# A change to a kernel

A Trainium2 kernel in raw Bass. Each change is traced through the code before it is run; then its result is given, and at the end why.

## The inputs

From the reference program:

~~~python
D_MODEL = 1024
BATCH = 1
SEQ = 256
DEPTH = 2
N_EVEN = (DEPTH + 1) // 2
N_ODD = DEPTH // 2
EPS = 1e-6
GDN_HEADS = D_MODEL // 256
GDN_DK = 128
GDN_DV = 128
GDN_CONV = 4
GDN_CHUNK = 64
SB_HEADS = D_MODEL // 128
SB_DH = 64
SB_BLOCK = 128
RET_HEADS = D_MODEL // 256
RET_DK = 256
RET_DV = 512
RET_CHUNK = 128
ROPE_BASE = 10000.0
FFN_HIDDEN = ((8 * D_MODEL // 3 + 255) // 256) * 256
GDN_QK = GDN_HEADS * GDN_DK
GDN_VW = GDN_HEADS * GDN_DV
SB_W = SB_HEADS * SB_DH
HYB_SPLITS = (GDN_QK, GDN_QK, GDN_VW, GDN_VW, GDN_HEADS, GDN_HEADS, SB_W, SB_W, SB_W)
HYB_IN = sum(HYB_SPLITS)
CONV_CH = 2 * GDN_QK + GDN_VW
MIX_W = GDN_VW + SB_W
RET_QK = RET_HEADS * RET_DK
RET_VW = RET_HEADS * RET_DV
RET_SPLITS = (RET_QK, RET_QK, RET_VW, RET_VW)
RET_IN = sum(RET_SPLITS)
MIX_WIDTH = D_MODEL
LRU_WIDTH = MIX_WIDTH // 2
LRU_BLOCKS = 8
LRU_BLOCK_DIM = LRU_WIDTH // LRU_BLOCKS
CONV_WIDTH = 4
LRU_C = 8.0
N_HEADS = 8
HEAD_DIM = (MIX_WIDTH - LRU_WIDTH) // N_HEADS
def setup_inputs(seed=0):
    out = dict(first_inputs(seed))
    for name, value in second_inputs(seed + 1).items():
        if name != "x":
            out[name + "_2"] = value
    return out
def setup_inputs(seed=0):
    import zlib
    import numpy as np
    out = dict(_drawn_inputs(seed))
    spreads = {}
    factors = {'sb_q_norm': 4.908,
     'sb_k_norm': 5.047,
     'lru_ba_2': 24.877,
     'lru_bx_2': 8.0,
     'cmp_pos_k_2': 33.556,
     'cmpk_b1_2': 50.342,
     'cmpk_b2_2': 64.0,
     'cmp_pos_v_2': 4.536,
     'cmpv_b1_2': 6.725,
     'cmpv_b2_2': 4.46,
     'gn_lru_g_2': 5.456,
     'gn_nsa_g_2': 5.116}
    for name, (base, spread) in spreads.items():
        noise = np.random.default_rng([zlib.crc32(name.encode()), seed]).standard_normal(out[name].shape)
        drawn = base * np.exp(spread * noise) if base else spread * noise
        out[name] = __import__('jax').numpy.asarray(drawn.astype(out[name].dtype))
    for name, factor in factors.items():
        out[name] = (out[name] * factor).astype(out[name].dtype)
    return out
~~~

## The kernel

This version passes the check below. Parts that the changes do not touch are left out, as marked.

~~~python
from contextlib import ExitStack
import numpy as np
import concourse.bass as bass
from concourse import mybir
F32 = mybir.dt.float32
F32R = mybir.dt.float32r
U32 = mybir.dt.uint32
ALU = mybir.AluOpType
AF = mybir.ActivationFunctionType
AX = mybir.AxisListType
P = 128
T = 256
D = 1024
KD = D // P
# ... lines 15 to 23 left out
NEXP = 128
# ... lines 25 to 29 left out
def _place(table, items):
    at = 0
# ... lines 32 to 52 left out
        self.handle, self.value, self.at, self.known = handle, 0, {}, False
    def up(self, name=None):
        self.value += 1
        if name is not None:
            self.mark(name)
        return self.handle, 1
# ... lines 59 to 61 left out
        self.at[name] = self.value
# ... lines 63 to 72 left out
    def then_inc(self, *a):
        return self
# ... lines 75 to 117 left out
    def get(self, n, shape=None):
        for s in self.spans:
            if s[1] - s[0] >= n:
                v = self.buf[:, s[0]:s[0] + n]
                s[0] += n
                if shape:
                    names = "abcd"[:len(shape)]
                    v = v.rearrange(f"p ({' '.join(names)}) -> p {' '.join(names)}", **dict(zip(names, shape)))
                return v
        raise MemoryError(f"{n} words: {self.spans}")
# ... lines 128 to 132 left out
def bc(v, shape):
    return v.to_broadcast(list(shape))
def quarter(i):
    return slice(i * 128, (i + 1) * 128)
def heads4(v):
    return v.rearrange("p (h t) -> p h t", h=4)
def program(nc, dr, out):
# ... lines 140 to 142 left out
    at = [nc.sbuf_base + (-nc.sbuf_base) % 32]
    def place(name, words, dt=F32, offset=None):
        if offset is None:
            offset = at[0]
            at[0] += 4 * words + (-4 * words) % 32
        return nc.alloc_sbuf_tensor_at(name, [P, words], dt, offset=offset)[:, :]
    o_g = at[0]
    gmem = place("gmem", 32768)
    hid = place("hid_r", 2 * FM * 256, F32R, o_g).rearrange("p (s k t) -> p s k t", s=2, k=FM)
    oT = place("ot_r", 2 * 16 * 256, F32R, o_g).rearrange("p (s k t) -> p s k t", s=2, k=16)
    alr = place("al_r", 3200, F32R, o_g)
    o_cr = at[0]
    cr = place("cr", 1024, F32R)
    crf = place("crf", 1024, F32, o_cr)
# ... lines 157 to 166 stand in the diff
    xs = nc.dram_tensor("xs", [P, 2048], F32, kind="Internal").ap()
    gs = nc.dram_tensor("gs", [NEXP, P, 256], F32, kind="Internal").ap()
# ... lines 169 to 175 stand in the diff
        return PS[:, i, :] if k == 1 else PS[:, i:i + k, :]
    def top(i):
        return gmem[:, 32768 - 1024 * (i + 1):32768 - 1024 * i]
    def col(name, i=0, n=1):
# ... lines 180 to 226 left out
    X = Trio("main", sem)
    N = Trio("norm", sem)
    C = Trio("conv", sem)
    G = Trio("gdn", sem)
    K = Trio("stick", sem)
# ... lines 232 to 234 left out
    L = Trio("lru", sem)
    Q = Trio("route", sem)
    Z = Trio("spread", sem)
# ... lines 238 to 243 left out
    cmp_in, lru_in, att_in, ln1_in, sub_in, ln2_in, xs_out = (
        [sem(f"{n}{l}") for l in range(2)] for n in ("cmp_in", "lru_in", "att_in", "ln1_in", "sub_in", "ln2_in", "xs_out"))
    zeroed, kin_made = Signal(sem("zeroed")), Signal(sem("kin_made"))
    spilled = [sem(f"spilled{i}") for i in range(8)]
    back_in = [sem(f"back_in{i}") for i in range(8)]
    out_sem = sem("out_sem")
    M = Room(gmem, [(0, 32768 - 4096)])
# ... lines 251 to 280 left out
    M = Room(gmem, [(2 * FM * 256, 32768 - 10240)])
# ... lines 282 to 285 left out
    M = Room(gmem, [(0, 32768 - 10240)])
# ... lines 287 to 304 left out
    M = Room(gmem, [(0, 32768)])
# ... lines 306 to 337 left out
    my = gmem[:, 32768 - 2048:32768].rearrange("p (a n) -> p a n", a=2)
    l1g, l1b = crf, ohm
    M = Room(gmem, [(16384, 32768)])
# ... lines 341 to 365 stand in the diff
        return br, a, h0, nh, 128 * (a + 1), st + 1 == len(BANKS) or BANKS[st + 1][0:2] != (br, a)
    def order(s):
        bg = Weave()
# ... lines 369 to 521 left out
    def tensor_program(pe):
# ... lines 523 to 528 left out
        def mm(o, pairs, first=True, final=True, skip=False):
            for i, (a, b) in enumerate(pairs):
                ins = pe.matmul(o, a, b, start=first and i == 0, stop=final and i == len(pairs) - 1,
                                skip_group_check=skip)
            return ins
# ... lines 534 to 543 left out
        def col_unit(o, src):
            j, hi, lo = next_unit()
            hi, lo = (v.rearrange("p (k n) -> p k n", k=KD) for v in (hi, lo))
            mm3(o, [(hi[:, k, :], lo[:, k, :], src[:, 0, k, :], src[:, 1, k, :])
                    for k in range(KD)]).then_inc(*W.pe.up(j))
        def row_unit(banks, src, i, of, n, kn, ku):
            j, hi, lo = next_unit()
            hi, lo = (v.rearrange("p (k n) -> p k n", k=kn) for v in (hi, lo))
# ... lines 552 to 557 left out
        def out_unit(b, src, k, k0, of):
            j, hi, lo = next_unit()
# ... lines 560 to 572 left out
        def modulate(m, q):
            j, hi, lo = next_unit()
# ... lines 575 to 1007 left out
        def mix_out_a(l, n, i):
            if i == 0:
                claim(0, 1)
            pe.wait_ge(*L.dve["lo", l])
# ... lines 1012 to 1014 left out
        def lru_norm(l):
# ... lines 1016 to 1019 left out
            ins.then_inc(*L.pe.up(("ss", l)))
            drained[2] = L.dve["ss", l]
        def mix_sum_a(l, n):
            pass
        def nsa_turn(l, a):
# ... lines 1025 to 1028 left out
            drained[b] = N.dve[("on", l), "lo", a, 1]
        def mix_out(l, k):
            if k == 4:
                claim(2, 3, 4, 5)
                pe.wait_ge(*N.dve[("on", l), "lo", 0, 1])
# ... lines 1034 to 1036 left out
        def layer_norm(tag, src, g, b_, split):
            if split:
                for a in range(2):
                    pe.wait_ge(*N.dve[tag, "x", a])
                    for g_n in range(2):
# ... lines 1042 to 1044 left out
                        drained[b] = N.dve[tag, "lo", a, g_n]
        def peer_start(l):
            pe.wait_ge(*N.dve[("l1", l), "lo", 1, 1])
# ... lines 1048 to 1053 left out
        def peer_scores(l):
            pe.wait_ge(sub_in[l], 32)
            pe.wait_ge(*X.act["pq", l, 7])
            for a in range(2):
                for c4 in range(4):
                    b = 4 + c4
                    claim(b)
                    for j in range(4):
                        i = 4 * c4 + j
                        ins = mm(bank(b)[:, quarter(j)], [(pqT[:, i, quarter(a)], skT[:, i % 2, :])])
                    ins.then_inc(*X.pe.up(("ps", l, a, c4)))
                    drained[b] = X.act["ps", l, a, c4]
        def router(l, a):
# ... lines 1067 to 1069 left out
            pe.wait_ge(*Q.dve["slot", l, a])
            for j in range(3):
                ins = pe.transpose(bank(6)[:, quarter(j)], slot[:, j, :], ident)
            ins.then_inc(*Q.pe.up(("slot", l, a)))
            drained[6] = Q.dve["keep", l, a]
            yield
        def spread(l, a):
            pe.wait_ge(*Q.dve["keep", l, a])
            for i in range(33):
                if i < 32:
                    yield
                if i:
                    g = (i - 1) % 2
                    claim(4 + g)
# ... lines 1084 to 1090 stand in the diff
                        yield
        def peer_u(l, e):
            claim(e % 4)
            col_unit(bank(e % 4)[:, 0:256], xr)
            drained[e % 4] = X.act["gelu", l, e]
        def peer_turn(l):
            claim(0, 1, 2, 3)
        def peer_v(l, e):
            pe.wait_ge(*X.dve["c", l, e])
            c = e % 2
            j, hi, lo = next_unit()
            for a in range(2):
                for n in range(2):
                    v = slice(n * 512, (n + 1) * 512)
                    ins = mm3(bank(2 * a + n), [(ccr[:, c, 0, quarter(a)], ccr[:, c, 1, quarter(a)], hi[:, v], lo[:, v])],
# ... lines 1106 to 1124 left out
    def scalar_program(act):
        n_split = [0]
        def f(o, a, func, **k):
            return act.activation(o, a, func, **k)
        def split():
# ... lines 1130 to 1136 left out
            hi = halves_of(j)[0]
            *first, (a, b, c) = parts_of(j)
            for a_, b_, c_ in first:
                f(hi[:, a_:b_], raws[j % NRAW][:, a_:b_], AF.Identity, scale=c_)
            if c is None:
                f(hi[:, a:b], raws[j % NRAW][:, a:b], AF.Copy).then_inc(*W.act.up(j))
            else:
                f(hi[:, a:b], raws[j % NRAW][:, a:b], AF.Identity, scale=c).then_inc(*W.act.up(j))
        def done():
            return W.pe[n_split[0] - 3]
        def root(T_, name, v):
            act.wait_ge(*T_.dve[name, "var"])
            f(v, v, AF.Sqrt).then_inc(*T_.act.up((name, "root")))
        def softplus(T_, name, v, tmp):
# ... lines 1151 to 1153 left out
            f(a, a, AF.Exp, scale=-1.0).then_inc(*T_.act.up((name, "exp")))
            act.wait_ge(*T_.dve[name, "w"])
            f(q, w, AF.Ln).then_inc(*T_.act.up((name, "ln")))
        def hi_of(tag, dst, a, g, b):
            act.wait_ge(*N.pe[tag, "t", a, g])
            f(dst[:, 0, 4 * g:4 * g + 4, quarter(a)], bank(b).rearrange("p (k t) -> p k t", k=4),
              AF.Copy).then_inc(*N.act.up((tag, "hi", a, g)))
        def prologue():
            act.wait_ge(start_in, 48)
            f(cact, col("c", 0, 8), AF.Silu).then_inc(*X.act.up("cact"))
            act.wait_ge(*X.act.now)
            f(ch, cact, AF.Copy).then_inc(*X.act.up("ch"))
            split()
            split()
            softplus(L, "lam", lam8, lamt)
        def modulate(m, q):
            split()
        def ada_norm(tag):
            h = norms[tag][0]
            ss = small_v[:, 0:2]
# ... lines 1174 to 1176 left out
            for a in range(2):
                f(h[:, a, :], x[:, a, :], AF.Square, accum_out=ss[:, a:a + 1]).then_inc(*N.act.up((tag, "sq", a)))
            root(N, tag, ss)
# ... lines 1180 to 1209 left out
        def gdn():
            for i in range(4):
# ... lines 1212 to 1215 left out
                f(gsq[i].rearrange("p h t -> p (h t)"), qkv[c][:, 2 * j:2 * j + 2, :].rearrange("p a t -> p (a t)"),
                  AF.Square).then_inc(*G.act.up(("sq", i)))
                yield
                yield
                act.wait_ge(*G.dve["eps", i])
# ... lines 1221 to 1227 stand in the diff
            f(beta3, gab[:, :, 4:8], AF.Sigmoid).then_inc(*G.act.up("beta"))
            act.wait_ge(*G.dve["ekd"])
            f(ekd, ekd, AF.Exp).then_inc(*G.act.up("ekd"))
# ... lines 1231 to 1257 left out
                act.wait_ge(*G.pe["o", a])
                f(oab[:, a, 0:512], bank(5 + a), AF.Copy).then_inc(*G.act.up(("o", a)))
            yield
# ... lines 1261 to 1267 stand in the diff
            for lv in range(7):
                yield
                yield
# ... lines 1271 to 1277 left out
        def stick():
            sq, sk, _ = sqkv
            tmp = sk_aT.rearrange("p h t -> p (h t)")[:, 0:1024].rearrange("p (a n) -> p a n", a=2)
            for c in range(2):
                act.wait_ge(*X.act["sqkv", c, 1])
# ... lines 1283 to 1289 stand in the diff
                f(dst[:, :, 128:256], bank(3).rearrange("p (k t) -> p k t", k=4), AF.Copy).then_inc(*K.act.up(("t", c, 1)))
            yield
            for g0 in range(0, 8, 2):
                z = PS[:, 2:4, 0:384]
                act.wait_ge(*K.pe["z", g0])
                if g0:
                    act.wait_ge(*K.dve["sp", g0 - 2])
                f(sk_ta, z, AF.Abs).then_inc(*K.act.up())
                act.wait_ge(*K.act.now)
                f(sk_ta, sk_ta, AF.Exp, scale=-1.0).then_inc(*K.act.up())
                act.wait_ge(*K.act.now)
                f(sk_ta, sk_ta, AF.Ln, bias=1.0).then_inc(*K.act.up(("ln", g0)))
# ... lines 1302 to 1326 left out
        def ffn_in(l, m, i):
            split()
            if i:
                b = m % 3
                s_ = sg[:, m % 4, :]
# ... lines 1332 to 1334 left out
                f(s_, bank(b)[:, 0:256], AF.Silu).then_inc(*X.act.up(("silu", l, m)))
                act.wait_ge(*X.dve["gu", l, m])
                f(hid[:, 0, m, :], s_, AF.Copy).then_inc(*X.act.up(("hid", l, m)))
# ... lines 1338 to 1351 left out
        def ret_products():
            ss = small_v[:, 0:8]
            for hh in range(4):
                for a in range(2):
# ... lines 1356 to 1359 left out
                    f(rob[a][:, e], bank(b), AF.Square,
                      accum_out=ss[:, 4 * a + hh:4 * a + hh + 1]).then_inc(*R.act.up(("sq", hh, a)))
# ... lines 1362 to 1382 left out
        def mix_col(l, i):
# ... lines 1384 to 1389 left out
            for j in range(i - 3 if i == 15 else i - 1, i + 1):
                c = MIX_COLS[j]
                src = bank(j // 2 % 2)[:, 256 * (j % 2):256 * (j % 2) + 256]
                bias = col(f"bin{l}", c)
# ... lines 1394 to 1397 left out
                elif c < 12:
                    f(nqT[:, c - 8, :], src, AF.Identity, bias=qb8[:, 4 * l + c - 8:4 * l + c - 7],
                      scale=0.125).then_inc(*X.act.up(("col", l, j)))
# ... lines 1401 to 1406 left out
        def cmp_hidden(l):
            act.wait_ge(*S.pe["h", l, 1])
            for i in range(2):
# ... lines 1410 to 1412 left out
                else:
                    act.wait_ge(*zeroed[l, "hv"])
                    f(hv4[:, :, :, 0:15], bc(h.unsqueeze(2), [64, 2, 4, 15]), AF.Gelu_apprx_tanh,
                      bias=col(f"b1v{l}")[0:64]).then_inc(*S.act.up(("h", l, 1)))
# ... lines 1417 to 1421 left out
        def lru_decay(l):
            for j, (dst, bias) in enumerate(((ra, "ba"), (ri, "bx"))):
                act.wait_ge(*L.pe["r", l, j])
                for m in range(4):
                    f(dst[:, m, :], PS[:, 4 + 2 * j + m // 2, 256 * (m % 2):256 * (m % 2) + 256], AF.Sigmoid,
                      bias=col(f"{bias}{l}", m)).then_inc(*L.act.up(("r", l, j) if m == 3 else None))
# ... lines 1428 to 1440 left out
        def lru_y(l):
            act.wait_ge(*L.dve["y", l])
            f(xr[:, 0, 0:4, :], gl, AF.Copy).then_inc(*L.act.up(("hi", l)))
            f(ra, gl, AF.Square).then_inc(*L.act.up(("sq", l)))
# ... lines 1445 to 1457 left out
        def att_exp(l, st):
# ... lines 1459 to 1464 left out
            for i in range(nh):
                hh = h0 + i
                f(dst[:, i, :], src[:, i, :], AF.Exp, bias=nmx[:, br, a, hh:hh + 1],
# ... lines 1468 to 1480 left out
        def nsa_turn(l, a):
            act.wait_ge(*S.dve["sum", l, a])
            if a == 0:
                act.wait_ge(*S.act["ss", l, 1])
            f(nscr, onsa[:, a, :], AF.Square, accum_out=rn[:, 2 + a:3 + a]).then_inc(*S.act.up(("ss", l, a)))
            hi_of(("on", l), xr, a, 1, 4 - a)
            if a == 0:
                root(S, ("on", l), rn[:, 2:4])
        def mix_out(l, k):
            split()
        def layer_norm(tag, src, g, b_, split_):
            root(N, tag, small_v[:, 24:28].rearrange("p (a s) -> p a s", s=2)[:, :, 1])
# ... lines 1493 to 1510 left out
        def router(l, a):
# ... lines 1512 to 1514 left out
            gt = slot[:, 2, :].rearrange("p (h k) -> p h k", h=8)
# ... lines 1516 to 1519 left out
        def spread(l, a):
            act.wait_ge(*Q.dve["keep", l, a])
            for i in range(33):
                if i < 32:
                    g = i % 2
                    if i > 1:
                        act.wait_ge(*Z.pe[l, a, i - 2])
                    elif a:
# ... lines 1528 to 1536 stand in the diff
                    yield
        late = []
# ... lines 1539 to 1545 stand in the diff
                spill(l)
# ... lines 1547 to 1555 stand in the diff
            halve(l, 0)
        def halve(l, e):
            act.wait_ge(*X.dve["w", l, e])
            if e >= 2:
                act.wait_ge(*W.pe[base_v[l] + e - 2])
            f(ccr[:, e % 2, 0, :], gel[e % 8], AF.Copy).then_inc(*X.act.up(("c", l, e)))
# ... lines 1562 to 1581 left out
    def vector_program(dve):
        n_split = [0]
        def ts(o, a, s1, s2, op0, op1=None):
            if op1 is None:
                return dve.tensor_scalar(o, a, s1, None, op0)
            return dve.tensor_scalar(o, a, s1, s2, op0, op1)
        def tt(o, a, b, op):
            return dve.tensor_tensor(o, a, b, op)
        def stt(o, a, s, b, op0, op1):
            return dve.scalar_tensor_tensor(out=o, in0=a, scalar=s, in1=b, op0=op0, op1=op1)
        def own(T_):
            dve.wait_ge(*T_.dve.now)
        def split():
# ... lines 1595 to 1598 left out
            hi, lo = halves_of(j)
            dve.wait_ge(*W.act[j])
            *first, (a, b, c) = parts_of(j)
            for a_, b_, c_ in first:
                stt(lo[:, a_:b_], raws[j % NRAW][:, a_:b_], c_, hi[:, a_:b_].bitcast(F32), ALU.mult, ALU.subtract)
            if c is None:
                tt(lo[:, a:b], raws[j % NRAW][:, a:b], hi[:, a:b].bitcast(F32), ALU.subtract).then_inc(*W.dve.up(j))
            else:
                stt(lo[:, a:b], raws[j % NRAW][:, a:b], c, hi[:, a:b].bitcast(F32), ALU.mult,
                    ALU.subtract).then_inc(*W.dve.up(j))
        def done():
            return W.pe[n_split[0] - 3]
        def zero(v, shape=None):
            o = ones[:, 0:1]
            for _ in range(len(shape or ()) - 2):
                o = o.unsqueeze(2)
            return ts(v, bc(o, shape or [v.shape[0], v.shape[1]]), 0.0, None, ALU.mult)
        def root(T_, name, v, scale, eps):
            own(T_)
            ts(v, v, scale, eps, ALU.mult, ALU.add).then_inc(*T_.dve.up((name, "var")))
            dve.wait_ge(*T_.act[name, "root"])
            dve.reciprocal(v, v).then_inc(*T_.dve.up((name, "rstd")))
        def newton(T_, name, y, v, t):
            own(T_)
            dve.tensor_single_scalar(t.bitcast(U32), v.bitcast(U32), 1, ALU.logical_shift_right).then_inc(*T_.dve.up())
            own(T_)
            ts(y.bitcast(U32), t.bitcast(U32), -1.0, float(0x5f3759df), ALU.mult, ALU.add).then_inc(*T_.dve.up())
            for i in range(3):
# ... lines 1627 to 1629 left out
                stt(t, t, -0.5, v, ALU.mult, ALU.mult).then_inc(*T_.dve.up())
                own(T_)
                stt(y, t, 1.5, y, ALU.add, ALU.mult).then_inc(*T_.dve.up(name if i == 2 else None))
        def softplus(T_, name, v, tmp):
# ... lines 1634 to 1636 left out
            stt(a, v, -1.0, v, ALU.mult, ALU.max).then_inc(*T_.dve.up((name, "abs")))
            dve.wait_ge(*T_.act[name, "exp"])
            ts(w, a, 1.0, None, ALU.add).then_inc(*T_.dve.up((name, "w")))
            dve.wait_ge(*T_.act[name, "ln"])
            ts(w, w, -1.0, None, ALU.add).then_inc(*T_.dve.up())
# ... lines 1642 to 1660 left out
        def prologue():
# ... lines 1662 to 1668 left out
            for l in range(2):
                ts(lam8[:, 4 * l:4 * l + 4], col(f"lam{l}", 0, 4), -1.0, None, ALU.mult).then_inc(*L.dve.up())
                ts(qb8[:, 4 * l:4 * l + 4], col(f"bin{l}", 8, 4), 0.125, None, ALU.mult).then_inc(*L.dve.up())
            softplus(L, "lam", lam8, lamt)
            own(L)
            ts(lam8, lam8, -8.0, None, ALU.mult).then_inc(*L.dve.up("lam"))
        def modulate(m, q):
# ... lines 1676 to 1684 left out
            if m == 3 and q == 3:
                own(X)
                stt(hy_aa, hy_aa, 1.0, hy_nm, ALU.add, ALU.mult).then_inc(*X.dve.up())
        def ada_norm(tag):
            h, sh, aa = norms[tag]
            ss = small_v[:, 0:2]
# ... lines 1691 to 1703 left out
            root(N, tag, ss, 1.0 / D, EPS) if tag != "hyb" else root_first(tag, ss)
            for a in range(2):
                own(N)
                stt(h[:, a, :], x[:, a, :], ss[:, a:a + 1], aa, ALU.mult, ALU.mult).then_inc(*N.dve.up())
# ... lines 1708 to 1712 left out
        def root_first(name, v):
            ts(v, v, 1.0 / D, EPS, ALU.mult, ALU.add).then_inc(*N.dve.up((name, "var")))
            dve.wait_ge(*N.act[name, "root"])
# ... lines 1716 to 1718 left out
        def conv(c):
            dve.wait_ge(*X.act["qkv", 2 * c + 1])
            own(C)
            for m in range(4):
                d = qkv[c][:, m, :]
                for j in range(4):
                    wc = col("hconv", j * 12 + c * 4 + m)
                    s = hy_cb[c][:, m, j:j + 256]
                    if j == 0:
                        ts(d, s, wc, None, ALU.mult).then_inc(*C.dve.up())
                    else:
                        own(C)
                        stt(d, s, wc, d, ALU.mult, ALU.add).then_inc(*C.dve.up(("cv", c) if m == j == 3 else None))
# ... lines 1732 to 1741 left out
        def gdn():
            q_, k_, v_ = qkv
            for i in range(4):
# ... lines 1745 to 1750 left out
                ts(tmp, bank(4 + i), EPS, None, ALU.add).then_inc(*G.dve.up(("eps", i)))
                dve.wait_ge(*G.act["root", i])
                dve.reciprocal(tmp, tmp).then_inc(*G.dve.up())
                own(G)
                stt(v, v, f, tmp, ALU.mult, ALU.mult).then_inc(*G.dve.up("unit qk" if i == 3 else None))
            dve.wait_ge(hyb_in, 112)
# ... lines 1757 to 1763 stand in the diff
            dve.wait_ge(*G.pe["cum"])
            dve.tensor_copy(gcs, bank(4)[:, 0:8]).then_inc(*G.dve.up())
            dve.tensor_copy(gtot, bank(4)[:, 8:16]).then_inc(*G.dve.up("gtot"))
            own(G)
            tt(ekd, gtot, gcs, ALU.subtract).then_inc(*G.dve.up("ekd"))
# ... lines 1769 to 1771 left out
            for a in range(2):
                yield
                dve.wait_ge(*G.pe["tok", a, 1])
                tt(vb[a], heads4(bank(6)), bc(beta3[:, a, :].unsqueeze(2), [P, 4, 128]),
# ... lines 1776 to 1779 left out
            tt(kbe, ktok[1], bc(be3[:, 1, :].unsqueeze(2), [P, 4, 128]), ALU.mult).then_inc(*G.dve.up())
            tt(kdec, ktok[0], bc(ekd3[:, 0, :].unsqueeze(2), [P, 4, 128]), ALU.mult).then_inc(*G.dve.up())
            for a in range(2):
                dve.wait_ge(*G.pe["gr", a])
                gr = heads4(bank(7))
                for hh in range(4):
                    i = a * 4 + hh
                    stt(ET[a][:, hh, :], gr[:, hh, :], gcs[:, i:i + 1], maskneg, ALU.subtract,
# ... lines 1788 to 1810 left out
            yield
            dve.wait_ge(*G.pe["ws"])
            dve.wait_ge(*G.act["u", 1])
# ... lines 1814 to 1820 stand in the diff
            root(G, "o", ss, 1.0 / 128, EPS)
            for a in range(2):
                o4 = oab[:, a, 0:512].rearrange("p (h e) -> p h e", h=4)
                own(G)
                tt(o4, o4, bc(ss[:, 4 * a:4 * a + 4].unsqueeze(2), [P, 4, 128]), ALU.mult).then_inc(*G.dve.up())
                own(G)
                tt(o4, o4, bc(gdnn.unsqueeze(1), [P, 4, 128]), ALU.mult).then_inc(*G.dve.up())
# ... lines 1828 to 1831 left out
        def levels(a):
            idb = bc(ident.unsqueeze(1), [P, 4, 128])
            b1, b2 = 4 + 2 * a, 5 + 2 * a
            for lv in range(7):
                mask = bc(con[:, 4 + lv, :].unsqueeze(1), [P, 4, 128])
# ... lines 1837 to 1840 left out
                if lv == 0:
                    dve.wait_ge(*G.pe["X", a, 0])
                    tt(Dm[a], idb, heads4(bank(b1)), ALU.subtract).then_inc(*G.dve.up(("Dm", a, 0)))
                    tt(DT[a], idb, NT[a], ALU.subtract).then_inc(*G.dve.up(("DT", a, 0)))
# ... lines 1845 to 1848 left out
                if lv < 6:
                    tt(Dm[a], Dm[a], heads4(bank(b1)), ALU.subtract).then_inc(*G.dve.up(("Dm", a, lv)))
                tt(DT[a], DT[a], heads4(bank(b2)), ALU.subtract).then_inc(*G.dve.up(("DT", a, lv)))
                yield
# ... lines 1853 to 1859 stand in the diff
                                  ALU.add).then_inc(*K.dve.up(("ss", c)))
            root(K, "rs", ss, 1.0 / 64, EPS)
            for c, g in ((0, sbq), (1, sbk)):
                v = sqkv[c].rearrange("p a (h e) -> p (a h) e", e=64)
                own(K)
                tt(v, v, bc(ss[:, 16 * c:16 * c + 16].unsqueeze(2), [P, 16, 64]), ALU.mult).then_inc(*K.dve.up())
                own(K)
                tt(v, v, bc(g.unsqueeze(1), [P, 16, 64]), ALU.mult).then_inc(*K.dve.up())
            sqv = sq.rearrange("p a n -> p (a n)")
            own(K)
            ts(sqv, sqv, 0.125, None, ALU.mult).then_inc(*K.dve.up("qk"))
# ... lines 1871 to 1875 left out
            mk = bc(sbmask.unsqueeze(1), [P, 2, 128])
            z = PS[:, 2:4, 0:384]
            for g0 in range(0, 8, 2):
                yield
                dve.wait_ge(*K.act["ln", g0])
                stt(sk_sp, z, 0.0, sk_ta, ALU.max, ALU.add).then_inc(*K.dve.up())
                dg = sk_sp.rearrange("p h (c t) -> p h c t", c=3)
                own(K)
                for c in (0, 2):
                    tt(dg[:, :, c, :], dg[:, :, c, :], mk, ALU.mult).then_inc(*K.dve.up(("sp", g0) if c else None))
# ... lines 1886 to 1889 left out
                ts(av_, z, 0.0, None, ALU.min).then_inc(*K.dve.up(("min", g0)))
# ... lines 1891 to 1897 left out
        def hybrid_turn():
# ... lines 1899 to 1903 left out
            stt(top(2), top(2), 1.0, nf0, ALU.add, ALU.mult).then_inc(*X.dve.up())
        def residual(name, gt, tmp, p_done):
            dve.wait_ge(*p_done)
            for a in range(2):
                for n in range(2):
                    e = slice(512 * n, 512 * n + 512)
# ... lines 1910 to 1913 left out
                    key = (name, i) if isinstance(name, str) else (*name, i)
                    tt(x[:, a, e], x[:, a, e], tmp[:, a, e], ALU.add).then_inc(*X.dve.up(key))
# ... lines 1916 to 1919 left out
        def mods(part):
# ... lines 1921 to 1923 left out
            for n in range(6 * part, 6 * part + 6):
                i = n % 2
                for q in range(4):
# ... lines 1927 to 1933 left out
                    for k in range(2):
                        if q + k:
                            own(A)
                        stt(acc[:, i, :], slot_[:, k * 512:(k + 1) * 512], cact[:, 2 * q + k:2 * q + k + 1],
                            own_b[:, i, :] if q + k == 0 else acc[:, i, :], ALU.mult,
                            ALU.add).then_inc(*A.dve.up(("aux", u) if k else ("bias", n) if q == 0 else None))
# ... lines 1940 to 1947 left out
        def ffn_in(l, m, i):
            split()
            if i:
                b = m % 3
                s_ = sg[:, m % 4, :]
# ... lines 1953 to 2002 left out
        def ret_turn():
            ss = small_v[:, 0:8]
# ... lines 2005 to 2151 left out
        def mix_sum_a(l, n):
# ... lines 2153 to 2155 left out
            for a in range(2):
                v = my[:, a, 512 * n:512 * n + 512]
                stt(v, bank(a), rn[:, a:a + 1], v, ALU.mult, ALU.add).then_inc(*X.dve.up(("out a", l, n, a)))
        def nsa_turn(l, a):
            lo_of(("on", l), xr, a, 1, 4 - a)
            if a == 0:
                dve.wait_ge(*S.act["ss", l, 0])
                root(S, ("on", l), rn[:, 2:4], 1.0 / 512, LN_EPS)
        def mix_out(l, k):
            split()
            if k == 7:
                dve.wait_ge(*done())
                dve.wait_ge(*S.dve[("on", l), "rstd"])
                for i in range(4):
                    a = i // 2
                    v = my[:, a, 512 * (i % 2):512 * (i % 2) + 512]
                    stt(v, bank(2 + i), rn[:, 2 + a:3 + a], v, ALU.mult, ALU.add).then_inc(*X.dve.up(("mix out", l, i)))
        def layer_norm(tag, src, g, b_, split_):
            st = small_v[:, 0:24].rearrange("p (a s) -> p a s", a=2)
            mv = small_v[:, 24:28]
# ... lines 2176 to 2186 left out
            root(N, tag, mv.rearrange("p (a s) -> p a s", s=2)[:, :, 1], 1.0, LN_EPS)
            own(N)
            for a in range(2):
                stt(x[:, a, :], src[:, a, :], mv[:, 2 * a:2 * a + 1], g, ALU.subtract, ALU.mult).then_inc(*N.dve.up())
                own(N)
                stt(x[:, a, :], x[:, a, :], mv[:, 2 * a + 1:2 * a + 2], b_, ALU.mult,
# ... lines 2193 to 2203 left out
        def top16(l, rows):
            for i in range(0, len(rows), 2):
                pair = rows[i:i + 2]
                at_ = [Q.dve.now, Q.dve.now]
                for step in range(5):
                    if step == 3:
                        yield
                    for r, (vals, v16, i16_) in enumerate(pair):
# ... lines 2212 to 2214 left out
                        elif step in (1, 4):
# ... lines 2216 to 2222 left out
        def router(l, a):
            s = sc2[a]
            if a == 0:
                dve.wait_ge(sub_in[l], 32)
                ts(rsm, i16, 0.0, None, ALU.mult).then_inc(*Q.dve.up())
            dve.wait_ge(*X.act["ps", l, 1, 3])
            yield from top16(l, [(s[:, i, :], sv[:, i, :], siu[:, i, :]) for i in range(16)])
# ... lines 2230 to 2248 stand in the diff
                own(Q)
                dve.tensor_copy(fl, src).then_inc(*Q.dve.up())
                own(Q)
                for g in range(2):
                    r = slice(64 * g, 64 * g + 64)
                    tt(big[:, r, :], bc(fl[:, r].unsqueeze(2), [P, 64, 16]), bc(i16.unsqueeze(1), [P, 64, 16]),
                       ALU.is_equal).then_inc(*Q.dve.up())
                    yield
                own(Q)
                for g in range(2):
                    bh = big[:, 64 * g:64 * g + 64, :].rearrange("p (h s) k -> p h s k", h=4)
                    tt(bh, bh, bc(f3[:, 4 * g:4 * g + 4, c, :].unsqueeze(2), [P, 4, 16, 16]),
# ... lines 2261 to 2263 left out
                for g in range(2):
                    r = slice(64 * g, 64 * g + 64)
                    dve.tensor_reduce(slot[:, c, r], big[:, r, :], AX.X, ALU.add).then_inc(*Q.dve.up())
                    yield
            gt = slot[:, 2, :].rearrange("p (h k) -> p h k", h=8)
            own(Q)
            tt(gt, cv, bc(cv[:, :, 0:1], [P, 8, 16]), ALU.subtract).then_inc(*Q.dve.up(("cv", l, a)))
# ... lines 2271 to 2275 left out
            own(Q)
            tt(gt, gt, bc(rsm[:, 8:16].unsqueeze(2), [P, 8, 16]), ALU.mult).then_inc(*Q.dve.up())
            own(Q)
# ... lines 2279 to 2286 stand in the diff
            for i in range(33):
                if i < 32:
                    g = i % 2
                    if i > 1:
# ... lines 2291 to 2300 stand in the diff
                    dve.wait_ge(*Z.pe[l, a, i - 1])
                    dve.tensor_copy(gmat[:, t4:t4 + 4, :], bank(4 + (i - 1) % 2).rearrange(
                        "p (t e) -> p t e", t=4)).then_inc(*Z.dve.up(("g", l, a, i - 1)))
# ... lines 2304 to 2307 left out
        def weigh(l, e):
            dve.wait_ge(back_in[e % 8], 16 * (16 * l + e // 8 + 1))
            if e == 0:
                own(Z)
            tt(gel[e % 8], gel[e % 8], gmat[:, :, e], ALU.mult).then_inc(*X.dve.up(("w", l, e)))
        def halve(l, e):
            dve.wait_ge(*X.act["c", l, e])
            tt(ccr[:, e % 2, 1, :], gel[e % 8], ccr[:, e % 2, 0, :].bitcast(F32),
               ALU.subtract).then_inc(*X.dve.up(("c", l, e)))
# ... lines 2317 to 2326 left out
        def peer_end(l):
            dve.wait_ge(*done())
            dve.wait_ge(ln2_in[l], 48)
            for i in range(4):
                a, e = i // 2, slice(512 * (i % 2), 512 * (i % 2) + 512)
                stt(x[:, a, e], xo[:, a, e], ALPHA, bank(i), ALU.mult, ALU.add).then_inc(*X.dve.up(("y", l, i)))
# ... lines 2333 to 2346 left out
    def sync_program(sp):
        n_load = [0]
        def load():
# ... lines 2350 to 2353 left out
            if j >= NRAW:
                sp.wait_ge(*W.dve[j - NRAW])
            src, n = units[j]
            sp.dma_start(raws[j % NRAW][:, 0:n], src).then_inc(raw_in[j % NRAW], 16)
        def reload(l, e):
            if e >= NEXP:
                return
# ... lines 2361 to 2366 stand in the diff
        for j in range(NRAW):
            load()
        for j in range(NU):
            for l in range(2):
                if j == base_v[l] - NEXP - 16:
                    sp.wait_ge(*N.dve[("l1", l), "x", 1])
                    sp.dma_start(xs, xmem).then_inc(xs_out[l], 16)
# ... lines 2374 to 2379 left out
        sp.wait_ge(*N.dve[("l2", 1), "x", 1])
        sp.dma_start(out.rearrange("(a p) n -> p a n", p=P), x).then_inc(out_sem, 16)
        sp.wait_ge(out_sem, 16)
    def pool_program(pool):
# ... lines 2384 to 2399 left out
        def aux(part):
            load(top(5 if part == 0 else 8), row("nm1" if part == 0 else "nf1"), nm1_in)
            for n in range(6 * part, 6 * part + 6):
                if n - 6 * part >= 2:
                    pool.wait_ge(*A.dve["bias", n - 2])
# ... lines 2405 to 2407 left out
                load(bias_of[part][0:1, n % 2, :], dr["rows"][o:o + 512].unsqueeze(0), bias_in[n % 2])
# ... lines 2409 to 2497 left out
    put("iota", np.tile(i, (P, 1)))
# ... lines 2499 to 2639 left out
~~~

## The check

Each version is built for the chip and then run in the instruction-level simulator with its race detector on. The run must end, and the outputs must be finite and agree with the reference within bounds. A version can fail by a data race, a semaphore race, a deadlock, NaN or inf, wrong values, a read of memory that it has not written, or a refusal by the build. The simulator fills memory that was never written with NaN and refuses most reads of bytes that still belong to an earlier tile.

## Change 1, to the kernel above

~~~diff
--- before.py
+++ after.py
@@ -157,10 +157,15 @@
     o_xr = at[0]
     xr = place("xr", 4096, F32R).rearrange("p (s k t) -> p s k t", s=2, k=KD)
     xrf = place("xrf", 4096, F32, o_xr)
-    xmem = place("xmem", 2048)
+    o_x = at[0]
+    xmem, ohr1 = place("xmem", 2048), place("oh_r1", 1024, F32R, o_x + 4096)
     wr = place("wr", NSPLIT * 2048, F32R).rearrange("p (i s n) -> p i s n", i=NSPLIT, s=2)
     cst0, cols = place("cst0", 512), place("cols", N_COL)
-    small_v, keepm, ohm = place("small", 336), place("keep", 768), place("oh", 1024)
+    small_v = place("small", 144)
+    o_keep = at[0]
+    keepm, keepr = place("keep", 1024), place("keep_r", 1024, F32R, o_keep)
+    o_oh = at[0]
+    ohm, ohr0 = place("oh", 1024), place("oh_r0", 1024, F32R, o_oh)
     rawm = place("raw", NRAW * UNIT)
     assert at[0] <= nc.sbuf_usable_end, (at[0], nc.sbuf_usable_end)
     PS = ctx.enter_context(nc.psum_tensor("psum", [P, 8, 512], F32))
@@ -169,7 +174,7 @@
     x = xmem.rearrange("p (a n) -> p a n", a=2)
     raws = [rawm[:, i * UNIT:(i + 1) * UNIT] for i in range(NRAW)]
     ident, ones, iota, tri = (cst0[:, quarter(i)] for i in range(4))
-    cact = small_v[:, 320:328]
+    cact = small_v[:, 132:140]
     ch, cl = cr[:, 0:8], cr[:, 8:16]
     gmat = gmem.rearrange("p (t e) -> p t e", t=T)
     def bank(i, k=1):
@@ -341,25 +346,28 @@
     skT, i16 = M.get(256, (2, 128)), M.get(16)
     pqT = gmem[:, 0:4096].rearrange("p (i t) -> p i t", i=16)
     sc2 = [M.get(2048, (16, 128)) for _ in range(2)]
-    keep = keepm.rearrange("p (j t) -> p j t", j=3)
+    keep = keepm.rearrange("p (j t) -> p j t", j=4)
+    gate_hi = keepr[:, 512:768]
     sv, si, sif = M.get(256, (16, 16)), M.get(256, (16, 16)), M.get(256, (16, 16))
-    cand = M.get(2048, (8, 256))
+    cand = M.get(640, (8, 80))
     cv, ci = M.get(128, (8, 16)), M.get(256)
     slot = M.get(384, (3, 128))
     big = M.get(2048, (128, 16))
     rsm = M.get(16)
     siu = si.bitcast(U32)
     cu3 = ci[:, 0:128].bitcast(U32).rearrange("p (h k) -> p h k", h=8)
-    oh = ohm.rearrange("p (i j n) -> p i j n", i=2, j=4)
-    oha = crf.rearrange("p (i j n) -> p i j n", i=2, j=4)
+    oh = [v.rearrange("p (j s n) -> p j s n", j=4, s=2) for v in (ohr0, ohr1)]
+    oha = cr.rearrange("p (i j n) -> p i j n", i=2, j=4)
+    ohaf = crf.rearrange("p (i j n) -> p i j n", i=2, j=4)
     gel = [xmem[:, i * 256:(i + 1) * 256] for i in range(8)]
+    NGEL = 4
     xo = xrf[:, 0:2048].rearrange("p (a n) -> p a n", a=2)
     l2g, l2b = xrf[:, 2048:3072], ohm
     ccr = cr.rearrange("p (i s t) -> p i s t", i=2, s=2)
     def head(hh):
         return slice(64 * (hh // 4), 64 * (hh // 4) + 64), hh % 4
-    lam8, lamt, qb8 = small_v[:, 200:208], small_v[:, 208:240], small_v[:, 240:248]
-    rn, rt = small_v[:, 248:252], small_v[:, 252:256]
+    lam8, lamt, qb8 = small_v[:, 76:84], small_v[:, 84:116], small_v[:, 116:124]
+    rn, rt = small_v[:, 124:128], small_v[:, 128:132]
     BANKS = [(br, a, h0, 4 - 2 * a) for br, a in ((0, 1), (1, 1), (0, 0), (1, 0)) for h0 in range(0, 8, 4 - 2 * a)]
     def bank_of(st):
         br, a, h0, nh = BANKS[st]
@@ -1084,7 +1092,7 @@
                     pe.wait_ge(*Z.dve["oh", l, a, i - 1])
                     pe.wait_ge(*Z.act["oh", l, a, i - 1])
                     for j in range(4):
-                        ins = mm(bank(4 + g)[:, quarter(j)], [(oh[:, g, j, :], oha[:, g, j, :])])
+                        ins = mm(bank(4 + g)[:, quarter(j)], [(oh[g][:, j, s_, :], oha[:, g, j, :]) for s_ in range(2)])
                     ins.then_inc(*Z.pe.up((l, a, i - 1)))
                     drained[4 + g] = Z.dve["g", l, a, i - 1]
                     if i < 32:
@@ -1221,7 +1229,7 @@
                 tmp = gsq[i].rearrange("p h t -> p (h t)")
                 f(tmp, tmp, AF.Sqrt).then_inc(*G.act.up(("root", i)))
             softplus(G, "dt", g_, small_v[:, 0:32])
-            nea = small_v[:, 40:44]
+            nea = small_v[:, 32:36]
             act.wait_ge(hyb_in, 112)
             f(nea, alog, AF.Exp).then_inc(*G.act.up("nea"))
             act.wait_ge(*X.dve["gab"])
@@ -1261,7 +1269,7 @@
             for a in range(2):
                 act.wait_ge(*G.act["o", a])
                 f(ET[a], oab[:, a, 0:512].rearrange("p (h e) -> p h e", h=4), AF.Square).then_inc(*G.act.up(("osq", a)))
-            root(G, "o", small_v[:, 100:108])
+            root(G, "o", small_v[:, 36:44])
             for a in range(2):
                 yield
         def levels(a):
@@ -1283,7 +1291,7 @@
                 if c:
                     act.wait_ge(*K.dve["ss", 0])
                 f(tmp, sqkv[c], AF.Square).then_inc(*K.act.up(("sq", c)))
-            root(K, "rs", small_v[:, 128:160])
+            root(K, "rs", small_v[:, 44:76])
             yield
             for c, dst in enumerate((sk_qT, sk_kT)):
                 act.wait_ge(*K.pe["t", c, 1])
@@ -1528,9 +1536,9 @@
                         act.wait_ge(*Z.pe[l, 0, 30 + i])
                     for j in range(4):
                         tk = 128 * a + 4 * i + j
-                        f(oha[:, g, j, :], iota, AF.Square, bias=keep[:, 0, tk:tk + 1]).then_inc(*Z.act.up())
+                        f(ohaf[:, g, j, :], iota, AF.Square, bias=keep[:, 0, tk:tk + 1]).then_inc(*Z.act.up())
                     act.wait_ge(*Z.act.now)
-                    f(oha[:, g, :, :], oha[:, g, :, :], AF.Relu, scale=-1.0,
+                    f(oha[:, g, :, :], ohaf[:, g, :, :], AF.Relu, scale=-1.0,
                       bias=1.0).then_inc(*Z.act.up(("oh", l, a, i)))
                     yield
                 if 0 < i < 32:
@@ -1539,7 +1547,7 @@
         def spill(l):
             e = late.pop()
             act.wait_ge(*X.act["gelu", l, e])
-            act.dma_start(gs[e], gel[e % 8]).then_inc(spilled[e % 8], 16)
+            act.dma_start(gs[e], gel[e % NGEL]).then_inc(spilled[e % 8], 16)
         def peer_u(l, e):
             split()
             if late:
@@ -1547,9 +1555,9 @@
             act.wait_ge(*done())
             if e == 0:
                 act.wait_ge(xs_out[l], 16)
-            if e >= 8:
-                act.wait_ge(spilled[e % 8], 16 * (16 * l + e // 8))
-            f(gel[e % 8], bank(e % 4)[:, 0:256], AF.Gelu_apprx_tanh).then_inc(*X.act.up(("gelu", l, e)))
+            if e >= NGEL:
+                act.wait_ge(spilled[(e - NGEL) % 8], 16 * (16 * l + (e - NGEL) // 8 + 1))
+            f(gel[e % NGEL], bank(e % 4)[:, 0:256], AF.Gelu_apprx_tanh).then_inc(*X.act.up(("gelu", l, e)))
             late.append(e)
         def peer_turn(l):
             spill(l)
@@ -1757,7 +1765,7 @@
             own(X)
             tt(g3, gab[:, :, 0:4], bc(dtb.unsqueeze(1), [P, 2, 4]), ALU.add).then_inc(*G.dve.up())
             softplus(G, "dt", g_, small_v[:, 0:32])
-            nea = small_v[:, 40:44]
+            nea = small_v[:, 32:36]
             dve.wait_ge(*G.act["nea"])
             own(G)
             stt(g3, g3, -1.0, bc(nea.unsqueeze(1), [P, 2, 4]), ALU.mult, ALU.mult).then_inc(*G.dve.up("g"))
@@ -1814,7 +1822,7 @@
             tt(vnew[1], vnew[1], heads4(bank(4)), ALU.subtract).then_inc(*G.dve.up("vnew"))
             yield
             yield
-            ss = small_v[:, 100:108]
+            ss = small_v[:, 36:44]
             for a in range(2):
                 dve.wait_ge(*G.act["osq", a])
                 dve.tensor_reduce(ss[:, 4 * a:4 * a + 4], ET[a], AX.X, ALU.add).then_inc(*G.dve.up())
@@ -1853,7 +1861,7 @@
         def stick():
             sq, sk, _ = sqkv
             tmp = sk_aT.rearrange("p h t -> p (h t)")[:, 0:1024].rearrange("p (a n) -> p a n", a=2)
-            ss = small_v[:, 128:160]
+            ss = small_v[:, 44:76]
             for c in range(2):
                 dve.wait_ge(*K.act["sq", c])
                 dve.tensor_reduce(ss[:, 16 * c:16 * c + 16], tmp.rearrange("p a (h e) -> p (a h) e", e=64), AX.X,
@@ -2230,19 +2238,29 @@
             own(Q)
             dve.tensor_copy(sif, siu).then_inc(*Q.dve.up())
             s4 = sv.rearrange("p (h c) k -> p h c k", c=2)
-            for g in range(2):
-                r = slice(4 * g, 4 * g + 4)
-                tt(cand[:, r, :].rearrange("p h (a b) -> p h a b", a=16), bc(s4[:, r, 0, :].unsqueeze(3), [P, 4, 16, 16]),
-                   bc(s4[:, r, 1, :].unsqueeze(2), [P, 4, 16, 16]), ALU.add).then_inc(*Q.dve.up())
-                yield
+            tt(cand[:, :, 0:16], bc(s4[:, :, 0, 0:1], [P, 8, 16]), s4[:, :, 1, :], ALU.add).then_inc(*Q.dve.up())
+            tt(cand[:, :, 16:72].rearrange("p h (a b) -> p h a b", a=7), bc(s4[:, :, 0, 1:8].unsqueeze(3), [P, 8, 7, 8]),
+               bc(s4[:, :, 1, 0:8].unsqueeze(2), [P, 8, 7, 8]), ALU.add).then_inc(*Q.dve.up())
+            yield
+            tt(cand[:, :, 72:80], s4[:, :, 0, 8:16], bc(s4[:, :, 1, 0:1], [P, 8, 8]), ALU.add).then_inc(*Q.dve.up())
+            yield
             own(Q)
             yield from top16(l, [(cand[:, hh, :], cv[:, hh, :], cu3[:, hh, :]) for hh in range(8)])
             cf = ci[:, 0:128].bitcast(U32)
             hi = ci[:, 128:256].bitcast(U32)
+            past, ix, jx = slot[:, 0, :], slot[:, 1, :], slot[:, 2, :]
             own(Q)
-            dve.tensor_single_scalar(hi, cf, 4, ALU.logical_shift_right).then_inc(*Q.dve.up())
+            ts(hi, cf, -8.0, 0.0, ALU.add, ALU.max).then_inc(*Q.dve.up())
+            ts(past, cf, -72.0, 0.0, ALU.add, ALU.max).then_inc(*Q.dve.up())
             own(Q)
-            dve.tensor_single_scalar(cf, cf, 15, ALU.bitwise_and).then_inc(*Q.dve.up())
+            dve.tensor_single_scalar(hi, hi, 3, ALU.logical_shift_right).then_inc(*Q.dve.up())
+            own(Q)
+            stt(ix, hi, 1.0, hi, ALU.min, ALU.add).then_inc(*Q.dve.up())
+            own(Q)
+            stt(jx, ix, -8.0, cf, ALU.mult, ALU.add).then_inc(*Q.dve.up())
+            tt(hi, hi, past, ALU.add).then_inc(*Q.dve.up())
+            own(Q)
+            tt(cf, jx, past, ALU.subtract).then_inc(*Q.dve.up())
             f3 = sif.rearrange("p (h c) k -> p h c k", c=2)
             for c, src in ((0, hi), (1, cf)):
                 fl = slot[:, 2, :]
@@ -2279,8 +2297,12 @@
             ts(slot[:, 0, :], slot[:, 0, :], -1.0, None, ALU.mult).then_inc(*Q.dve.up(("slot", l, a)))
             yield
             dve.wait_ge(*Q.pe["slot", l, a])
-            dve.tensor_copy(keep[:, :, a * 128:(a + 1) * 128],
-                            bank(6)[:, 0:384].rearrange("p (j t) -> p j t", j=3)).then_inc(*Q.dve.up(("keep", l, a)))
+            dve.tensor_copy(keep[:, 0:2, quarter(a)],
+                            bank(6)[:, 0:256].rearrange("p (j t) -> p j t", j=2)).then_inc(*Q.dve.up())
+            dve.tensor_copy(gate_hi[:, quarter(a)], bank(6)[:, 256:384]).then_inc(*Q.dve.up())
+            own(Q)
+            tt(keep[:, 3, quarter(a)], bank(6)[:, 256:384], gate_hi[:, quarter(a)].bitcast(F32),
+               ALU.subtract).then_inc(*Q.dve.up(("keep", l, a)))
             yield
         def spread(l, a):
             dve.wait_ge(*Q.dve["keep", l, a])
@@ -2291,10 +2313,17 @@
                         dve.wait_ge(*Z.pe[l, a, i - 2])
                     elif a:
                         dve.wait_ge(*Z.pe[l, 0, 30 + i])
-                    for j in range(4):
-                        tk = 128 * a + 4 * i + j
-                        ts(oh[:, g, j, :], iota, keep[:, 1, tk:tk + 1], keep[:, 2, tk:tk + 1], ALU.is_equal,
-                           ALU.mult).then_inc(*Z.dve.up(("oh", l, a, i) if j == 3 else None))
+                    elif g:
+                        dve.wait_ge(xs_out[l], 16)
+                    tk = slice(128 * a + 4 * i, 128 * a + 4 * i + 4)
+                    key, g_hi, g_lo = (bc(v[:, tk].unsqueeze(2), [P, 4, 128])
+                                       for v in (keep[:, 1, :], gate_hi.bitcast(F32), keep[:, 3, :]))
+                    hi, lo = oh[g][:, :, 0, :], oh[g][:, :, 1, :]
+                    tt(lo, bc(iota.unsqueeze(1), [P, 4, 128]), key, ALU.is_equal).then_inc(*Z.dve.up())
+                    own(Z)
+                    tt(hi, lo.bitcast(F32), g_hi, ALU.mult).then_inc(*Z.dve.up())
+                    own(Z)
+                    tt(lo, lo.bitcast(F32), g_lo, ALU.mult).then_inc(*Z.dve.up(("oh", l, a, i)))
                     yield
                 if i:
                     t4 = 128 * a + 4 * (i - 1)
@@ -2361,6 +2390,7 @@
             if e == 0:
                 for k in range(8):
                     sp.wait_ge(spilled[k], 16 * (16 * l + 16))
+                sp.wait_ge(*Z.dve["g", l, 1, 31])
             if e >= 8:
                 sp.wait_ge(*X.dve["c", l, e - 8])
             sp.dma_start(gel[e % 8], gs[e]).then_inc(back_in[e % 8], 16)
~~~

### Trace

1. Hunks in order.
- Layout: `ohr1` (F32R, 1024 words) aliases `xmem` at `o_x + 4096` bytes; `small` 336→144 words; `keep` 768→1024 with alias `keepr`; alias `ohr0` over `ohm`.
- `cact` moves to 132:140.
- `keep` gets 4 planes; `gate_hi` is plane 2 as F32R; `cand` 256→80 per head; `oh` becomes two buffers `[j, s, n]`; `oha` is F32R `cr`, `ohaf` its F32 view; `NGEL = 4`; `lam8`, `lamt`, `qb8`, `rn`, `rt` move.
- PE `spread`: two accumulated float32r matmuls per quarter of bank 4+g.
- `nea`, gdn `ss`, stick `ss` move, on ACT and DVE.
- ACT `spread`: Square into `ohaf`, Relu into `oha`.
- `spill` and `peer_u`: `gel[e % NGEL]`, new `spilled` wait.
- DVE `router`: 80 candidates, new index decode, gate split into hi and lo.
- DVE `spread`: three `tt` per group, new `xs_out` wait.
- `reload`: new wait on `Z.dve["g", l, 1, 31]`.

2. Space and `small_v`. SBUF changes by −192 + 256 = +64 words, 256 bytes per partition; the total cannot be formed from the printed lines. `cand` shrinks by 1408 words. New ranges: 0:32, `nea` 32:36, 36:44, 44:76, `lam8` 76:84, `lamt` 84:116, `qb8` 116:124, `rn` 124:128, `rt` 128:132, `cact` 132:140. All are disjoint and below 144, and ACT and DVE agree on each. Other uses of `small_v` may stand in lines left out.

3. What `ohr1` overlays. Byte 4096 is word 1024, so `oh[1]` is `xmem[1024:2048]`, that is `x[:, 1, :]` and `gel[4..7]`. Can the first write overtake the save `sp.dma_start(xs, xmem).then_inc(xs_out[l], 16)`? The first write of `oh[1]` is a=0, i=1, where `elif g:` runs `dve.wait_ge(xs_out[l], 16)`. The semaphore is per layer and has one DMA. That wait also covers the earlier writes of `x`, since the DMA waited for `N.dve[("l1", l), "x", 1]`. `peer_end` reads `xo`, not `x`.

4. The gel ring. During `peer_u` only `gel[0..3]`, words 0:1024, are written, so they stay clear of `oh[1]`. `spilled[k]` takes 16 spills per layer, 256 counts. The wait for e names spill e−4.
- e=4, l=0: `spilled[0] >= 16`, spill 0, which read `gel[0]`.
- e=11: `spilled[7] >= 16`, spill 7, slot 3 = 11 % 4.
- e=12: `spilled[0] >= 32`, spill 8, slot 0.
- e=127, l=1: `spilled[3] >= 16*(16+15+1) = 512`, spill 123, slot 3.
Could a second DMA fill the count? The next on that semaphore is spill e+4, issued after gelu e+4, later on ACT. Spill e−4 is issued in `peer_u(e-3)`, so the wait can be met. Final counts stay `16*(16l+16)`, matching `reload`.

5. Reload over `oh[1]`. Reloads 4..7 write `gel[4..7]`. The last PE read of `oh[1]` is a=1, group 31, signalled by `Z.pe[l, 1, 31]`. The copy named `("g", l, 1, 31)` runs after `dve.wait_ge(*Z.pe[l, a, i - 1])` at i=32. SP waits for it at e=0, before issuing any reload, which orders all of them. A cycle would need that copy to depend on a reload or on a load that SP issues behind this wait; `weigh` reads `gmat[:, :, e]` over all tokens and does `own(Z)` at e=0, which places `spread` before it. The `order` lines are left out.

6. `oh` reuse across groups. For i>1 DVE waits `Z.pe[l, a, i-2]`; for a=1, i=0,1 it waits groups 30, 31 of a=0, same parity. Inside a group: `lo` written, `own(Z)`, `hi` from `lo`, `own(Z)`, `lo` overwritten. The named increment sits on the last. `oh[0]` over `l1g/l1b` memory: `l1b = ohm` is last read by the l1 norm, upstream of `Q.dve["keep", l, a]` through PE and ACT waits.

7. Candidate set. With ranks (i, j) in sorted lists, a top-16 pair needs (i+1)(j+1) ≤ 16. Row i=0 keeps j 0..15 (columns 0:16); i=1..7 keeps j 0..7 (16:72), and i=1 needs j ≤ 7; i=8..15 keeps j=0 (72:80). Every needed pair is there, and all 80 columns are written before `own(Q)`. Sorted order comes from `top16`, partly left out; the printed `cv[:, :, 0:1]` subtraction uses element 0 as the maximum.

8. Decode, with hi=max(c−8,0)>>3, past=max(c−72,0), ix=min(hi,1)+hi, jx=c−8·ix.
- c=5: hi 0, ix 0, jx 5 → (0,5).
- c=15: hi 7>>3=0 → (0,15).
- c=16: hi 1, ix 2, jx 0 → (1,0).
- c=71: hi 7, ix 8, jx 7 → (7,7).
- c=72: hi 8, ix 9, jx 0, past 0 → (8,0).
- c=79: hi 71>>3=8, jx 7, past 7 → i=15, j=0.
All match the layout. The Trainium skill, "VectorE: DVE Perf Modes", states integer operands are converted to fp32, exact below 2^24.

9. Neighbours in the decode. First pair: both read `cf`, write `hi` and `past`. Then come `stt(jx, ix, -8.0, cf, ...)` and `tt(hi, hi, past, ALU.add)` with no wait between; they share no bytes. The earlier read of `hi` by `stt(ix, ...)` is closed by the `own(Q)` before `jx`. `tt(cf, jx, past)` follows `own(Q)`. In the loop, `own(Q)` precedes the write of `fl = slot[:, 2, :]`, which is `jx`. The writes to `slot` come earlier than before: for a=1, PE's transposes of a=0 are finished, because DVE already waited `Q.pe["slot", l, 0]` in router a=0, whose `sv` and `cand` buffers it shares and so must follow.

10. Gate split. `gate_hi` is written under `keepr` and read back through the same tensor by `bitcast(F32)`; plane 2 of `keepm` is no longer read. Planes 0, 1, 3 are written under `keepm`. `own(Q)` waits for both copies, so `("keep", l, a)` covers ACT's bias read of plane 0 and PE's claim of bank 6. The `tt` has one PSUM input, as the skill's "PSUM — Partial Sum Buffer" requires.

11. Matmuls. `mm` sets start on s=0 and stop on s=1 for each quarter j. The next quarter's start clears the bank's bits but not its data, and quarter j is complete by then. Both operands are float32r, written under float32r names: `oh` by DVE, `oha` by the Relu. Values 0/1 are exact, and hi+lo restores the gate. The Relu reads `ohaf` after `act.wait_ge(*Z.act.now)`. The Square's F32 write lies under `oha` until the Relu overwrites it; on the builder's view of such aliases the Trainium skill does not say.

12. Aliased names. `x[:, 1, :]` bytes are rewritten under `xmem` by reloads 4..7 before `weigh` reads them; `l2b = ohm` is loaded by a DMA in lines left out.

13. Weighing. No printed line shows a race, a count error or a wrong index. The riskiest new access is `oh[1]` over `xmem`: opened safely by `dve.wait_ge(xs_out[l], 16)` and closed by `sp.wait_ge(*Z.dve["g", l, 1, 31])`. Residual risks are the 256 extra bytes and a build rule on float32r aliases. The version is expected to pass.

Verdict before the run: it passes the check (chance of passing: 77 in 100).

### Result

The version passed the check. It also gave the right result on a Trainium2 chip.

## Why change 1 passed

A near version read memory that it had not written, or went out of bounds:

~~~text
RuntimeError: Attempt to read data for sbuf tensor keep_63 (id: 20) accessed memory that's potentially conflicting with
  - keep_r_64 (line 148, 
~~~

From that version to this one:

~~~diff
--- before.py
+++ after.py
@@ -2317,5 +2317,6 @@
                         dve.wait_ge(xs_out[l], 16)
                     tk = slice(128 * a + 4 * i, 128 * a + 4 * i + 4)
-                    key, g_hi, g_lo = (bc(keep[:, j, tk].unsqueeze(2), [P, 4, 128]) for j in (1, 2, 3))
+                    key, g_hi, g_lo = (bc(v[:, tk].unsqueeze(2), [P, 4, 128])
+                                       for v in (keep[:, 1, :], gate_hi.bitcast(F32), keep[:, 3, :]))
                     hi, lo = oh[g][:, :, 0, :], oh[g][:, :, 1, :]
                     tt(lo, bc(iota.unsqueeze(1), [P, 4, 128]), key, ALU.is_equal).then_inc(*Z.dve.up())
~~~

The change lays two tensors over the same bytes: `keepm` ("keep", F32) and `keepr` ("keep_r", F32R), both at `o_keep`. Plane 2, words 512:768, is now written only under the second name, by `dve.tensor_copy(gate_hi[:, quarter(a)], bank(6)[:, 256:384])` with `gate_hi = keepr[:, 512:768]`. Planes 0, 1 and 3 are written through `keep`.

The deciding rule comes from the check and the message: the simulator refuses most reads under one tensor name of bytes last written under another.

The near version took `g_hi` from `keep[:, j, tk]` with j = 2, that is, through `keepm`. The message names that pair of tensors: a read of `keep_63` conflicting with `keep_r_64`. It prints no instruction; the only reader of `g_hi` is `tt(hi, lo.bitcast(F32), g_hi, ALU.mult)`, first met at l=0, a=0, i=0, words 512:516.

This version reads `gate_hi.bitcast(F32)`, which stays on `keepr`, and takes `key` and `g_lo` from `keep[:, 1, :]` and `keep[:, 3, :]`, each under the name that wrote it. Ordering is the same in both versions: `dve.wait_ge(*Q.dve["keep", l, a])` opens `spread`. Both forms address the same bytes as F32, so the near version would likely have read the right values on a chip (not run).

The trace in hindsight. Step 10 decided it: `gate_hi` is written under `keepr` and read back through the same tensor, and plane 2 of `keepm` is not read. That is the very line the near version lacked.

One phrase of step 6 is wrong: `oh[0]` lies over `l1b = ohm` only, while `l1g = crf` lies under `oha`.

The run settles the doubts of steps 2, 11 and 13: the 256 extra bytes fit, and the build accepts the float32r aliases and the `ohaf`/`oha` pair. Steps 5, 6, 7 and 12 rested partly on left-out lines: `order`, the l1 norm's reads of `l1b`, the sorting in `top16`, and the load of `l2b`. The result bears them out.

To carry over. When a change places a float32r tensor over an existing float32 tensor and moves a write to the new name, check that every read of those words goes through the name that wrote them, with `bitcast` on that view rather than the old view.
